# A change to a kernel

A Trainium2 kernel in raw Bass. Each change is traced through the code before it is run; then its result is given, and at the end why.

## The inputs

From the reference program:

~~~python
D_MODEL = 1024
BATCH = 1
SEQ = 256
DEPTH = 1
CHUNK = 64
Q_BLOCK = 128
EPS = 1e-6
FOX_HEADS = 4
FOX_DIM = 128
GDN_HEADS = 4
GDN_DK = 128
GDN_DV = 128
GDN_CONV = 4
SB_HEADS = 4
SB_DIM = 128
MEM_TOKENS = 256
MEM_HEADS = 4
MEM_DIM = 128
D_FF = 2816
FFN_CONV = 3
N_BRANCH = 3
FOX_W = FOX_HEADS * FOX_DIM
GDN_KW = GDN_HEADS * GDN_DK
GDN_VW = GDN_HEADS * GDN_DV
SB_W = SB_HEADS * SB_DIM
MEM_W = MEM_HEADS * MEM_DIM
IN_SPLITS = (
    FOX_W, FOX_W, FOX_W, FOX_HEADS,
    GDN_KW, GDN_KW, GDN_VW, GDN_HEADS, GDN_HEADS, GDN_VW,
    SB_W, SB_W, SB_W,
    N_BRANCH * D_MODEL,
)
N_IN = sum(IN_SPLITS)
D_MIX = D_MODEL
N_ATTN_HEADS = 8
ATTN_HEAD_DIM = 64
D_ATTN = N_ATTN_HEADS * ATTN_HEAD_DIM
D_POOL = D_MIX - D_ATTN
POOL_WINDOWS = (2, 4, 8, 16)
N_POOL_GROUPS = len(POOL_WINDOWS)
POOL_GROUP_DIM = D_POOL // N_POOL_GROUPS
D_IN = 3 * D_ATTN + D_POOL
MOBA_BLOCK = 256
MOBA_TOPK = 3
Q_CHUNK = 32
N_MEM = 256
XA_HEADS = 4
XA_HEAD_DIM = D_MODEL // XA_HEADS
def setup_inputs(seed=0):
    out = dict(first_inputs(seed))
    for name, value in second_inputs(seed + 1).items():
        if name != "x":
            out[name + "_2"] = value
    return out
def setup_inputs(seed=0):
    import zlib
    import numpy as np
    out = dict(_drawn_inputs(seed))
    spreads = {}
    factors = {'norm_mix': 3.277,
     'fox_qnorm': 8.0,
     'fox_knorm': 8.0,
     'gdn_onorm': 6.936,
     'gate_bias': 8.0,
     'norm_xq': 8.0,
     'norm_mem': 8.0,
     'mq_norm': 8.0,
     'mk_norm': 8.0,
     'norm_ffn': 12.602,
     'ffn_conv_b': 24.774,
     'ffn1_pre_g_2': 64.0,
     'ffn1_post_g_2': 64.0,
     'mix_pre_g_2': 48.081,
     'pool_scale_2': 56.432,
     'mix_post_g_2': 54.945,
     'xa_pre_g_2': 8.0,
     'mem_g_2': 6.633,
     'xa_post_g_2': 63.22,
     'ffn2_pre_g_2': 64.0,
     'ffn2_post_g_2': 64.0}
    for name, (base, spread) in spreads.items():
        noise = np.random.default_rng([zlib.crc32(name.encode()), seed]).standard_normal(out[name].shape)
        drawn = base * np.exp(spread * noise) if base else spread * noise
        out[name] = __import__('jax').numpy.asarray(drawn.astype(out[name].dtype))
    for name, factor in factors.items():
        out[name] = (out[name] * factor).astype(out[name].dtype)
    return out
~~~

## The kernel

This version passes the check below. Parts that the changes do not touch are left out, as marked.

~~~python
from contextlib import ExitStack
import numpy as np
import concourse.bass as bass
from concourse import mybir
F32 = mybir.dt.float32
F32R = mybir.dt.float32r
ALU = mybir.AluOpType
ACT = mybir.ActivationFunctionType
AX_X = mybir.AxisListType.X
P = 128
T = 256
NT = T // P
D = 1024
KD = D // P
HD = 128
NH = 4
# ... lines 17 to 43 left out
def param_columns():
    col, n = {}, 0
    for name, rows in [("norm_mix", 8), ("norm_xq", 8), ("norm_mem", 8), ("norm_ffn", 8), ("ffn1_pre_g_2", 8),
                       ("mix_pre_g_2", 8), ("xa_pre_g_2", 8), ("mem_g_2", 8), ("ffn2_pre_g_2", 8),
                       ("gdn_conv", 48), ("fox_qnorm", 1), ("fox_knorm", 1), ("gdn_onorm", 1),
# ... lines 49 to 52 left out
    n = 128
    for name, rows in [("ffn_conv", 3 * 2 * KF), ("ffn_conv_b", 2 * KF), ("gate_bias", 24), ("pool_scale_2", 4)]:
        col[name] = n
        n += rows
# ... lines 57 to 63 stand in the diff
         "g_vb": 1.0, "l_mask": 1.7, "l_u": 0.9, "l_t": 0.45, "l_uc": 0.63, "l_xc": 0.62, "l_x": 0.9, "l_upd": 0.65, "g_uw": 1.8, "g_u": 0.6, "g_w": 0.63,
         "g_bc": 0.9, "g_egc": 0.63, "g_qg": 0.6, "r_ws": 0.9, "r_vn": 0.6, "r_o": 2.6, "r_oc": 0.63, "r_s": 1.1,
         ("sc", "fox"): 1.3, ("sm", "fox"): 1.25, ("ex", "fox"): 0.9, ("pn", "fox"): 0.85, ("pt", "fox"): 0.67,
         ("pc", "fox"): 0.5, ("pv", "fox"): 0.65, ("oc", "fox"): 0.35,
# ... lines 68 to 76 left out
BEHIND = {"nd": "nr", "nh": "nt", "cv_add": "cv_mul", "cv_silu": "cv_add", "yl": "yh", "mixh": "mix", "mixl": "mixh",
          "hn_sum": "hn_sq"}
def low(c, part=1):
    return ("lo", c) if c else (("lo", 0, 0), ("low_right",))[part]
class Plan:
    def __init__(self):
        self.steps, self.number, self.engine = [], {}, {}
        self.count = {"pe": 0, "act": 0, "dve": 0, "pool": 0}
        self.clock, self.ended = {"pe": 0.0, "act": 0.0, "dve": 0.0, "pool": 0.0}, {}
# ... lines 86 to 113 left out
    def take(self, user, banks, reader):
        self.bank_wait[user] = [r for r in dict.fromkeys(self.bank_read.get(b) for b in banks) if r]
        for b in banks:
            self.bank_read[b] = reader
def build_chunks(w):
# ... lines 119 to 121 left out
    def cols(name, c0, x, banks, evac, **k):
        out.append(dict(kind="A", srcs=[((0, 256), kpn(w[name][:, c0:c0 + 256]))], x=x, banks=banks, evac=evac, **k))
# ... lines 124 to 127 left out
    def wide(name, c0, x, evac, banks=None, **k):
        out.append(dict(kind="W", srcs=[((0, 256), kpn(w[name][:, c0:c0 + 256]))], x=x, banks=banks or two_banks(), evac=evac, **k))
    def vals(name, c0, x, evac, banks=None, halves=(0, 1), **k):
        banks = banks or two_banks()
        for half in halves:
            out.append(dict(kind="V", half=half, srcs=[((0, 512), kpn(w[name][512 * half:512 * half + 512, c0:c0 + 512]))],
                            x=x, banks=banks, evac=evac if half else None, **k))
# ... lines 135 to 138 left out
                            x=x, banks=base if type(base) is tuple else tuple(range(base, base + 4)), evac=evac if nth == n - 1 else None, name=name))
    win = "w_in"
    for i in range(6):
        cols(win, GQ + 256 * i, "x", (2 + i % 2,), "conv", i=i)
# ... lines 143 to 150 stand in the diff
            wide(win, c0 + 256 * i, "x", "add", to=what, i=i)
    vals(win, SV, "x", "vcopy", to="sv")
    for i in range(2):
        wide(win, GZ + 256 * i, "x", "add", to="gz", i=i)
    for i in range(12):
        wide(win, GATES + 256 * i, "x", "add", to="gate", i=i)
# ... lines 157 to 162 left out
    for i in range(2):
        wide("w_mkv", 256 * i, "m1", "add", ((2, 3), (0, 1))[i], to="mk", i=i)
    for i in range(2):
        wide("w_mq", 256 * i, "x", "add", ((2, 3), (0, 1))[i], to="mq", i=i)
    vals("w_mkv", 512, "m1", "vcopy", (2, 3), to="mv")
    def xa_k(i, banks=None):
        wide("xa_wkv_2", 256 * i, "m2", "add", banks, to="xk", i=i)
    def xa_v(i, banks=None):
        vals("xa_wkv_2", 1024 + 512 * i, "m2", "vcopy", banks, to="xv%d" % i)
# ... lines 172 to 192 left out
    win = "w_in_2"
# ... lines 194 to 206 left out
    for ch in out[-2:]:
        ch["by_token"] = True
    first = len(out)
    ffn(2, "ffn2_w_gate_2", "ffn2_w_up_2", "ffn2_w_down_2", 0, "post", 4)
    out[first]["by_token"] = True
    for c in out:
        c.setdefault("name", "")
        c.setdefault("by_token", False)
    return out
def build_plan(chunks):
    pl = Plan()
    pl.chunks = chunks
# ... lines 219 to 224 left out
    def input_of(step):
        engine, name, *args = step
        if name == "hn_sum" and args[0] == "mk0":
            return pl.ended.get(("nl", "norm_xq", KD - 1), 1e9)
        if name == "sc" and args == ["mem", 1]:
# ... lines 230 to 235 stand in the diff
            return pl.ended.get(("heads_apart",), 1e9)
# ... lines 237 to 242 stand in the diff
            if to and ch.get("to") == to and ch.get("i") == i and ch["evac"]:
                return pl.ended.get(("copy" if i is None else "add", c), 1e9)
        return 0.0
    def fits(chain):
        link_ = chain[0]
        ready_ = finished.get(id(chain), 0.0)
# ... lines 249 to 255 left out
    def low_part(force=False):
        if pending and (force or not side or pl.ended["hi", pending[0]] <= max(pl.clock["dve"], pl.clock["pe"]) + LATE):
            pl.add("dve", "lo", pending.pop())
    def hook(force=False):
        chosen = [chain for chain in side if chain and (force or fits(chain))]
        links = [chain.pop(0) for chain in chosen]
        for i in range(max((len(link_) for link_ in links), default=0)):
            for chain, link_ in zip(chosen, links):
                if i < len(link_) and not callable(link_[i]):
                    finished[id(chain)] = place(link_[i], finished.get(id(chain), 0.0))
# ... lines 266 to 422 left out
        pl.ready[c], pl.ready[last_] = ready["y5", chunks[c]["j"]], ready["y5", chunks[last_]["j"]]
        pl.ready[gate_], pl.fresh[gate_], ready["x"] = [], ("nl2", name), None
        pl.norm_base[name] = base
# ... lines 426 to 480 left out
    def fill_and_turn(c, name, base):
# ... lines 482 to 485 left out
        if chunks[c]["evac"] == "vcopy":
            pl.add("act", "copy", c)
        else:
            pl.add("dve", "add", c)
    def norm_turn(name, base, into="x", beside={}, js=None):
        pl.norm_base[name] = base
        for j, ks in enumerate(turns(name)):
# ... lines 493 to 496 left out
            for step in beside.get(j, ()):
# ... lines 498 to 502 left out
    def hn(*jobs):
        links = [[("act", "hn_sq", jobs[0])]]
        for n, job in enumerate(jobs):
# ... lines 506 to 511 stand in the diff
             [("pe", "g_turn", t), ("act", "g_kb", t), ("dve", "g_vb", t)]]
        c += [[("pool", "l_mask", t, 0), ("pe", "l_u", t, 0), ("dve", "l_upd", t, 0)]]
        for l in range(1, LEVELS):
# ... lines 515 to 545 left out
    pl.add("dve", "params_c")
# ... lines 547 to 562 left out
    a += hn("gq0", "gk0", "gq1", "gk1")
    for t in range(2):
        a += gdn(t)
    a += hn("go0", "go1")
    side.append(a)
# ... lines 568 to 574 stand in the diff
    c += 2
    b += heads_of("fox", list(range(NH)))
    if not any(chain is b for chain in side):
        side.append(b)
# ... lines 579 to 585 left out
    if not any(chain is b for chain in side):
# ... lines 587 to 725 left out
def two_blocks_kernel(nc, w, out):
# ... lines 727 to 729 left out
    with ExitStack() as fixed:
        def sb(name, shape, dt=F32, stack=fixed):
            return stack.enter_context(nc.sbuf_tensor(name, shape, dt))
# ... lines 733 to 735 left out
        x = sb("x_tok", [P, NT, D])
        xhl = sb("xhl", [P, KD, 2, T], F32R)
        xh, xl = xhl[:, :, 0, :], xhl[:, :, 1, :]
        ident = sb("ident", [P, P])
# ... lines 740 to 742 left out
        small = sb("small", [P, 64])
        eps = small[:, 0:1]
        ms = small[:, 32:34]
        msb = small[:, 54:56]
        eb = small[:, 56:58]
        rn = small[:, 34:36]
        fbias, alog, dtb, ealog = (small[0:4, 36 + i:37 + i] for i in range(4))
# ... lines 750 to 755 stand in the diff
        r1 = ExitStack()
        sbm = sb("sbm", [P, P], stack=r1)
        sba = sb("sba", [P, P], stack=r1)
# ... lines 759 to 767 left out
        sq_ = sb("sq_", [P, NH, T], stack=r1)
        fq_ = sb("fq_", [P, NH, T], stack=r1)
        gq_ = sb("gq_", [P, NH, T], stack=r1)
        gates = sb("gates", [P, 24, T], stack=r1)
        gcols = sb("gcols", [P, NT, 3, 4], stack=r1)
        r1a = ExitStack()
        fk_ = sb("fk_", [P, NH, T], stack=r1a)
        sk_ = sb("sk_", [P, NH, T], stack=r1a)
        fv_ = sb("fv_", [P, NT, 512], stack=r1a)
        sv_ = sb("sv_", [P, NT, 512], stack=r1a)
        S1 = sb("S1", [P, 512], stack=r1a)
        PT1 = sb("PT1", [P, 512], stack=r1a)
# ... lines 780 to 782 left out
        gM, gAT, gX, gY, gU, gMs0, gMs1, gKb, gVb, gKt, gS = (
            sb(nm, [P, NH, P], stack=r1a) for nm in
            ("gM", "gAT", "gX", "gY", "gU", "gMs0", "gMs1", "gKb", "gVb", "gKt", "gS"))
# ... lines 786 to 797 left out
        gain = sb("gain", [P, D], stack=r2p)
        m2hl = sb("m2hl", [P, KD, 2, T], F32R, stack=r2p)
        m2h, m2l = m2hl[:, :, 0, :], m2hl[:, :, 1, :]
        xk_ = sb("xk_", [P, KD, T], stack=r2p)
        xv_ = sb("xv_", [P, NT, D], stack=r2p)
        r2 = ExitStack()
        mk_ = sb("mk_", [P, NH, T], stack=r2)
# ... lines 805 to 808 left out
        mq_ = sb("mq_", [P, NH, T], stack=r2)
# ... lines 810 to 823 left out
        qk_ = sb("qk_", [P, KD, T], stack=r5)
# ... lines 825 to 830 left out
        win = sb("win", [P, 2, T], stack=r5)
# ... lines 832 to 856 left out
        banks = fixed.enter_context(nc.psum_tensor("banks", [P, 8, 512], F32))
        def bank(i):
            return banks[:, i, :]
        def sem(name):
            return fixed.enter_context(nc.semaphore(name))
        pe_done, act_done, dve_done, pool_done = (sem(s) for s in ("pe_done", "act_done", "dve_done", "pool_done"))
# ... lines 863 to 866 left out
        act_link, dve_link, pool_link = sem("act_link"), sem("dve_link"), sem("pool_link")
        def at(name, *args):
            return plan.number[(name, *args)]
# ... lines 870 to 883 left out
        def chunk_of(to, i):
            return max(c for c, ch in enumerate(chunks)
                       if (ch.get("to") == to or ch["evac"] == to) and (i is None or ch.get("i") == i))
# ... lines 887 to 889 left out
        def run(e, engine, steps):
            n = 0
            for eng, name, args in plan.steps:
# ... lines 893 to 896 left out
                steps[name](*args)
# ... lines 898 to 905 left out
        xs1 = gates[:, 16:24, :].rearrange("p a b -> p (a b)").rearrange("p (t d) -> p t d", t=NT)
        BOTH = {"x": xhl, "m1": mhl, "m2": m2hl}
        XHL = {"x": (xh, xl), "m1": (mh, ml), "m2": (m2h, m2l), "ym": (y2h, y2l), "y5": (y5h, y5l),
               "h0": (hh, hl), "h1": (hh, hl), "h2": (hh, hl)}
        for br in range(3):
            XHL[f"y{br}"] = (ybh[br], ybl[br])
# ... lines 912 to 918 stand in the diff
        HN = {}
        for i in range(2):
            s = slice(2 * i, 2 * i + 2)
# ... lines 922 to 932 stand in the diff
        def lane(kind, h):
            l = 1 if kind == "fox" else h % 2
            s, pt = {"fox": (S1, PT1), "mem": (S2[l], PT2[l])}.get(kind, (S5[l], PT5[l]))
            return s, pt, 4 + 2 * l, 5 + 2 * l, nmx[l], rsm[l], rrc[l]
# ... lines 937 to 945 left out
        def values(kind, h):
            return {"fox": lambda: fv_[:, :, h * HD:(h + 1) * HD], "mem": lambda: mv_[:, :, h * HD:(h + 1) * HD],
# ... lines 948 to 950 left out
        def per_head(t):
            return t.rearrange("p (h e) -> p h e", h=NH)
# ... lines 953 to 956 left out
        def _(sp):
            sp.dma_start(x[:, :, :], w["x"].rearrange("(t p) d -> p t d", p=P)).then_inc(x_in, 16)
            sp.dma_start(prow, w["params"].rearrange("(j r) c -> r j c", r=P)).then_inc(par_in, 16)
            for c, ch in enumerate(chunks):
# ... lines 961 to 967 left out
                for (a, b), src in ch["srcs"]:
                    dst = raw[c % RING][:, 0:src.shape[1] * width(ch)].rearrange("p (k n) -> p k n", n=width(ch))
                    sp.dma_start(dst[:, :, a:b], src).then_inc(raw_in[c % RING], 16)
# ... lines 971 to 975 left out
            sp.wait_ge(out_done, 16 * 2 * NT)
        @block.gpsimd
        def _(pool):
            linked = [0]
            def link(ins):
                linked[0] += 1
                ins.then_inc(pool_link, 1)
                pool.wait_ge(pool_link, linked[0])
# ... lines 984 to 986 left out
            def consts():
# ... lines 988 to 990 left out
                pool.memset(eps, EPS).then_inc(pool_done, 1)
# ... lines 992 to 1025 left out
            def l_mask(t, l):
# ... lines 1027 to 1033 left out
                pool.tensor_tensor(gMs[l % 2][:, :, :], gM[:, :, :], level(l).unsqueeze(1).to_broadcast([P, NH, P]),
                                   ALU.mult).then_inc(pool_done, 1)
            def mem_load():
                pool.wait_ge(pe_done, at("mm", chunk_of("gated", 1) - 4, 1))
                pool.dma_start(memx[:, :, :], w["mem"].rearrange("(t p) d -> p t d", p=P)).then_inc(mem_in, 16)
                pool.memset(small[:, 60:61], 0.0).then_inc(pool_done, 1)
            def gain_load(i):
# ... lines 1041 to 1045 left out
                pool.dma_start(gain[:, :], w[name].to_broadcast([P, D])).then_inc(gains_in, 16)
                pool.memset(small[:, 61:62], 0.0).then_inc(pool_done, 1)
            def mem2_load():
                pool.wait_ge(dve_done, at("nd", "norm_mem", 1))
                pool.dma_start(memx[:, :, :], w["mem_2"].rearrange("(t p) d -> p t d", p=P)).then_inc(mem2_in, 16)
                pool.memset(small[:, 62:63], 0.0).then_inc(pool_done, 1)
# ... lines 1052 to 1063 left out
            def pl_win(g):
                pool.wait_ge(dve_done, at("add", chunk_of("pin", g // 2)))
# ... lines 1066 to 1077 left out
        def _(pe):
# ... lines 1079 to 1093 left out
            def multiply(c, part, quarters):
# ... lines 1095 to 1103 left out
                for t in () if ch["kind"] == "R" or 0 not in quarters else (part,):
                    for step in plan.bank_wait.get(("mm", c, t), []):
# ... lines 1106 to 1158 left out
                else:
                    if ch["name"] == "w_out" and part == 0:
                        pe.wait_ge(dve_done, at("mixl", ch["j"]))
                    for half in quarters:
                        by_token = ch["last"] or ch["by_token"]
                        t, q = (part, half) if by_token else (half, part)
                        for step in plan.bank_wait.get(("mm", c, half), []) if part == 0 else []:
# ... lines 1166 to 1175 left out
            def nt(name, j):
                src = xs1 if name == "norm_mix" else xs
# ... lines 1178 to 1197 left out
            def rows0p():
                pe.wait_ge(dve_done, at("rows0"))
                for i in range(3):
                    ins = pe.matmul(bank(4 + i // 2)[0:4, (i % 2) * T:(i % 2 + 1) * T], ident[0:12, 4 * i:4 * i + 4], R12,
                                    start=True, stop=True)
                ins.then_inc(pe_done, 1)
            def rows6():
                pe.wait_ge(dve_done, at("rows5"))
                pe.wait_ge(dve_done, at("params_c"))
                for t in range(NT):
                    for j, row in enumerate((BETA, BEGC, ETAIL)):
                        o = (t * 3 + j) * 4
                        ins = pe.transpose(bank(4)[:, o:o + 4], row[:, t * P:(t + 1) * P], ident[0:4, 0:4])
                ins.then_inc(pe_done, 1)
            def hn_sum(job):
                dst, sq, rr, b, *_ = HN[job]
                pe.wait_ge(act_done, at("hn_sq", job))
                if job[:2] == "mk":
                    pe.wait_ge(dve_done, at("nl", "norm_xq", KD - 1))
                if job == "go0":
                    pe.wait_ge(dve_done, at("r_s", 1))
# ... lines 1219 to 1224 stand in the diff
                for n in range(4):
                    o = 512 * i + n * P
                    ins = pe.matmul(bank(5)[:, 4 * i + n:4 * i + n + 1], xv_[:, 0, o:o + P], ones[:, 0:1], start=True, stop=True)
                ins.then_inc(pe_done, 1)
            def g_dec(t):
# ... lines 1230 to 1236 left out
                pe.matmul(per_head(bank(4)), gdec[:, s], picks[:, :, s], start=True, stop=True).then_inc(pe_done, 1)
            def g_kk(t):
                pe.wait_ge(dve_done, at("g_mask", t))
                pe.wait_ge(dve_done, at("hn_mul", "gk1"))
# ... lines 1241 to 1305 left out
            def sc(kind, h):
                s_, pt_, b, *_ = lane(kind, h)
                p = before(kind, h)
                if p is not None and kind in AHEAD:
                    pe.wait_ge(*((dve_done, at("sm", kind, p)) if kind in ("fox", "moba") else (act_done, at("ex", kind, p))))
                elif p is not None:
                    pe.wait_ge(act_done, at("oc", kind, p))
# ... lines 1313 to 1320 stand in the diff
                    pe.wait_ge(dve_done, at("hn_mul", "mk0"))
                    if h:
                        pe.wait_ge(dve_done, at("hn_mul", "mk1"))
                elif kind == "moba":
                    pe.wait_ge(dve_done, at("add", chunk_of("qk", 2 + h // 4)))
                else:
                    pe.wait_ge(dve_done, at("add", chunk_of("xq", h)))
                for t in range(NT):
                    q = slice(t * P, (t + 1) * P)
                    o, keys = bank(b)[:, span(kind, t)], slice(0, (t + 1) * P)
                    if kind == "fox":
                        scores, decay = (fq_[:, h, q], fk_[:, h, keys]), (fdec[:, q], picks[:, h, keys])
                        for i, (a, v) in enumerate((decay, scores) if t else (scores, decay)):
                            ins = pe.matmul(o, a, v, start=(i == 0), stop=(i == 1))
                    elif kind == "mem":
                        ins = pe.matmul(o, mq_[:, h, q], mk_[:, h, :], start=True, stop=True)
                    elif kind == "moba":
                        r = slice(64 * (h % 2), 64 * (h % 2) + 64)
                        ins = pe.matmul(o, qk_[r, h // 2, q], qk_[r, 4 + h // 2, keys], start=True, stop=True)
                    else:
                        for k in range(2):
                            ins = pe.matmul(o, qk_[:, 2 * h + k, q], xk_[:, 2 * h + k, :], start=(k == 0), stop=(k == 1))
# ... lines 1343 to 1365 left out
            def pv(kind, h):
# ... lines 1367 to 1369 left out
                if kind in ("mem", "xa", "moba", "fox"):
                    pe.wait_ge(act_done, at("copy", chunk_of({"mem": "mv", "xa": "xv1", "moba": "bv", "fox": "fv"}[kind], None)))
# ... lines 1372 to 1383 left out
            def z_s(h):
                if h:
                    pe.wait_ge(act_done, at("z_oc", h - 1))
                else:
                    pe.wait_ge(act_done, at("oc", "fox", NH - 1))
                    pe.wait_ge(dve_done, at("add", chunk_of("sk", 1)))
                pe.matmul(bank(6)[:, 0:T], sk_[:, h, 0:P], sq_[:, h, :], start=True, stop=True)
                pe.matmul(bank(6)[:, T:T + P], sk_[:, h, P:T], sq_[:, h, P:T], start=True, stop=True).then_inc(pe_done, 1)
            def z_rc(h):
# ... lines 1393 to 1397 left out
                pe.matmul(bank(7)[:, P:T], ones[:, :], PT1[:, T:T + P], start=False, stop=True).then_inc(pe_done, 1)
            def z_o(h):
                pe.wait_ge(act_done, at("z_x", h))
                pe.wait_ge(act_done, at("copy", chunk_of("sv", None)))
                pe.matmul(bank(6)[:, 0:T], sv_[:, 0, h * HD:(h + 1) * HD], S1[:, 0:T], start=True, stop=False)
                pe.matmul(bank(6)[:, P:T], sv_[:, 1, h * HD:(h + 1) * HD], S1[:, T:T + P], start=False, stop=True).then_inc(pe_done, 1)
# ... lines 1404 to 1413 left out
        def _(act):
            linked = [0]
            def link(ins):
                linked[0] += 1
                ins.then_inc(act_link, 1)
                act.wait_ge(act_link, linked[0])
            nc.scalar.preload_act_table_set(LOG_EXP)
            def tables(phase):
                ins = nc.scalar.preload_act_table_set(LOG_EXP)
                act.activation(small[:, 59:60], eps, ACT.Copy).then_inc(act_done, 1)
            def hi(c, part=None):
# ... lines 1425 to 1427 left out
                act.activation(columns(whi, c, part), columns(raw, c, part), ACT.Copy).then_inc(act_done, 1)
            def ns(name, t, h=None):
                src, junk = NORM[name][0], (xs1 if name == "norm_mix" else xs)
# ... lines 1431 to 1445 left out
                act.activation(junk[:, t, s], src[:, t, s], ACT.Square, accum_out=(msb if h else ms)[:, t:t + 1]).then_inc(act_done, 1)
# ... lines 1447 to 1453 left out
            def root(t, sum_, bias):
                link(act.activation(rn[:, t:t + 1], sum_[:, t:t + 1], ACT.Ln, bias=bias, scale=1.0 / D))
                act.activation(rn[:, t:t + 1], rn[:, t:t + 1], ACT.Exp, scale=-0.5).then_inc(act_done, 1)
            def nh(name, j):
                act.wait_ge(pe_done, at("nt", name, j))
                act.wait_ge(dve_done, at("params_c"))
# ... lines 1460 to 1468 left out
            def rows2():
# ... lines 1470 to 1474 left out
                act.activation(E2, E2, ACT.Ln, bias=1.0).then_inc(act_done, 1)
            def rows4():
                act.wait_ge(dve_done, at("rows3"))
                act.activation(EGC, gc[:, :], ACT.Exp)
                act.activation(ETAIL, TAIL, ACT.Exp).then_inc(act_done, 1)
            def cv_mul(c):
# ... lines 1481 to 1483 left out
                for m in range(2):
                    ins = act.activation(dst[:, 2 * (i % 2) + m, :], bank(chunks[c]["banks"][0])[:, m * T:(m + 1) * T], ACT.Copy,
                                         scale=pcolumn("gdn_conv", 3 * 12 + 2 * i + m))
# ... lines 1487 to 1492 left out
            def copy(c):
                ch = chunks[c]
                act.wait_ge(pe_done, at("mm", c, 1))
                for t in range(NT):
                    ins = act.activation(TO[ch["to"]][:, t, :], bank(ch["banks"][t]), ACT.Copy)
                ins.then_inc(act_done, 1)
            def gzs():
                act.wait_ge(dve_done, at("add", chunk_of("gz", 1)))
                act.activation(gz_[:, :, :], gz_[:, :, :], ACT.Silu)
                nc.scalar.preload_act_table_set(LOG_EXP)
                act.activation(small[:, 59:60], eps, ACT.Copy).then_inc(act_done, 1)
            def gsig(br):
                g = gates[:, 8 * br:8 * br + 8, :]
                act.wait_ge(dve_done, at("add", chunk_of("gate", 11)))
                for f in range(8):
                    ins = act.activation(g[:, f, :], g[:, f, :], ACT.Sigmoid, bias=pcolumn("gate_bias", 8 * br + f))
                ins.then_inc(act_done, 1)
            def hn_sq(job):
                dst, sq, rr, b, *_ = HN[job]
                if job[0] in "fm":
                    act.wait_ge(dve_done, at("add", chunk_of(job[:2], int(job[2]))))
                act.activation(mat(sq), dst, ACT.Square).then_inc(act_done, 1)
            def hn_r(job):
                dst, sq, rr, b, g, inv, f, gate = HN[job]
                act.wait_ge(pe_done, at("hn_sum", job))
                if job in HN_BEFORE:
# ... lines 1519 to 1524 stand in the diff
            def q_r():
                act.wait_ge(pe_done, at("q_sum", 1))
                link(act.activation(q_root, bank(5)[:, 0:8], ACT.Ln, bias=eps, scale=1.0 / HD))
                act.activation(q_root, q_root, ACT.Exp, scale=-0.5).then_inc(act_done, 1)
            def g_exp(t):
                act.wait_ge(dve_done, at("g_mask", t))
                act.activation(gM[:, :, :], gM[:, :, :], ACT.Exp)
                act.activation(gAT[:, :, :], gAT[:, :, :], ACT.Exp).then_inc(act_done, 1)
            def g_kb(t):
                act.wait_ge(pe_done, at("g_turn", t))
                act.wait_ge(dve_done, at("rows7"))
                for h in range(NH):
                    act.activation(gKb[:, h, :], bank(4)[:, h * P:(h + 1) * P], ACT.Copy, scale=gcols[:, t, 1, h:h + 1])
                    ins = act.activation(gKt[:, h, :], bank(4)[:, h * P:(h + 1) * P], ACT.Copy, scale=gcols[:, t, 2, h:h + 1])
                ins.then_inc(act_done, 1)
            def l_uc(t, l):
                act.wait_ge(pe_done, at("l_u", t, l))
                act.activation(gU[:, :, :], per_head(bank(4)), ACT.Copy).then_inc(act_done, 1)
            def g_w(t):
                act.wait_ge(pe_done, at("g_uw", t))
                act.activation(gU[:, :, :], per_head(bank(5)), ACT.Copy).then_inc(act_done, 1)
            def g_egc(t):
                act.wait_ge(pe_done, at("g_bc", t))
                act.activation(gX[:, :, :], per_head(bank(4)), ACT.Exp).then_inc(act_done, 1)
            def r_oc(t):
                act.wait_ge(pe_done, at("r_o", t))
                act.activation(gq_[:, :, t * P:(t + 1) * P], per_head(bank(5)), ACT.Copy).then_inc(act_done, 1)
            def ex(kind, h):
# ... lines 1553 to 1557 left out
                src = s_ if kind in ("fox", "moba") else bank(b)
                for t in range(NT):
                    ins = act.activation(s_[:, span(kind, t)], src[:, span(kind, t)], ACT.Exp, bias=nm[:, t:t + 1],
                                         scale=q_root[:, 2 * h + t:2 * h + t + 1] if kind == "mem" else f, accum_out=rs[:, t:t + 1])
                ins.then_inc(act_done, 1)
            def pc(kind, h):
# ... lines 1564 to 1568 left out
                act.activation(pt_[:, 0:n], bank(b)[:, 0:n], ACT.Copy).then_inc(act_done, 1)
            def oc(kind, h):
# ... lines 1571 to 1576 left out
                elif kind == "moba":
                    r = slice(64 * (h % 2), 64 * (h % 2) + 64)
                    ins = act.activation(y5h[r, h // 2, :], bank(b)[r, 0:T], ACT.Copy)
                else:
                    ins = act.activation(y5h[:, 2 * h:2 * h + 2, :], bank(b).rearrange("p (a b) -> p a b", a=2), ACT.Copy)
                ins.then_inc(act_done, 1)
            def z_e(h):
# ... lines 1584 to 1588 left out
                f = float(HD) ** -0.5
                n = T + P
                act.activation(S1[:, 0:n], bank(6)[:, 0:n], ACT.Copy, scale=f)
                link(act.activation(PT1[:, 0:n], bank(6)[:, 0:n], ACT.Abs, scale=f))
                link(act.activation(PT1[:, 0:n], PT1[:, 0:n], ACT.Exp, scale=-1.0))
                act.activation(PT1[:, 0:n], PT1[:, 0:n], ACT.Ln, bias=1.0).then_inc(act_done, 1)
            def z_x(h):
                act.wait_ge(dve_done, at("z_w", h))
                act.activation(S1[:, 0:T + P], S1[:, 0:T + P], ACT.Exp).then_inc(act_done, 1)
            def z_oc(h):
                act.wait_ge(pe_done, at("z_o", h))
# ... lines 1600 to 1606 stand in the diff
            def mixh(q):
                act.wait_ge(dve_done, at("mix", q))
                act.activation(xh[:, 2 * q:2 * q + 2, :], gates[:, 2 * q:2 * q + 2, :], ACT.Copy).then_inc(act_done, 1)
            def ca(i):
# ... lines 1611 to 1614 left out
                for a, c in enumerate((cg, cu)):
                    for m in range(2):
                        f = a * KF + 2 * i + m
                        ins = act.activation(CA[i % 2][:, a, m * T:(m + 1) * T], bank(chunks[c]["banks"][0])[:, m * T:(m + 1) * T],
                                             ACT.Identity, scale=pcolumn("ffn_conv", 2 * 2 * KF + f), bias=pcolumn("ffn_conv_b", f))
# ... lines 1620 to 1631 left out
            def fh(f, i):
                act.wait_ge(dve_done, at("fm", f, i))
                act.activation(hh[:, 2 * i:2 * i + 2, :], mat(SG[i % 2]), ACT.Copy).then_inc(act_done, 1)
# ... lines 1635 to 1653 left out
        def _(dve):
            linked = [0]
            def link(ins):
                linked[0] += 1
                ins.then_inc(dve_link, 1)
                dve.wait_ge(dve_link, linked[0])
# ... lines 1660 to 1662 left out
            def params_c():
# ... lines 1664 to 1666 left out
                dve.tensor_scalar(gsc, pcolumn("fox_qnorm"), float(HD) ** -0.5, None, ALU.mult).then_inc(dve_done, 1)
            def nd(name, t, h=None):
                dst, s = xs1 if name == "norm_mix" else xs, half_of(h)
                dve.wait_ge(act_done, at("nr", name, t))
                dve.tensor_scalar(dst[:, t, s], NORM[name][0][:, t, s], rn[:, t:t + 1], None, ALU.mult).then_inc(dve_done, 1)
            def first_half(t):
                dve.tensor_scalar(eb[:, t:t + 1], ms[:, t:t + 1], 1.0 / D, EPS, ALU.mult, ALU.add).then_inc(dve_done, 1)
# ... lines 1674 to 1679 left out
            def nl(name, k):
                dve.wait_ge(act_done, at("nh", name, turn_of(name, k)))
                _, h_, l_ = NORM[name]
                dve.scalar_tensor_tensor(l_[:, k, :], turned(name, k), pcolumn(name, k), h_[:, k, :], ALU.mult, ALU.subtract).then_inc(dve_done, 1)
# ... lines 1684 to 1689 left out
            def rows0():
                dve.wait_ge(pe_done, at("mm", chunk_of("rows", None), 1))
                dve.tensor_copy(R12, bank(chunks[chunk_of("rows", None)]["banks"][0])[0:12, 0:T]).then_inc(dve_done, 1)
            def rows1():
# ... lines 1694 to 1697 left out
                dve.tensor_scalar(W2[:, 0, :], bank(5)[0:4, 0:T], fbias, -1.0, ALU.add, ALU.mult).then_inc(dve_done, 1)
# ... lines 1699 to 1717 left out
            def rows5():
                dve.wait_ge(act_done, at("rows4"))
                dve.tensor_tensor(BEGC, BETA, EGC, ALU.mult).then_inc(dve_done, 1)
# ... lines 1721 to 1724 left out
            def heads_apart():
                dve.wait_ge(pool_done, at("consts2"))
                for first, row in ((32, cf), (64, gc)):
                    ins = dve.tensor_tensor(picks[first:first + 4, :, :], sel, row.unsqueeze(1).to_broadcast([4, NH, T]), ALU.mult)
                ins.then_inc(dve_done, 1)
            def cv_add(c):
# ... lines 1731 to 1733 left out
                for s in (1, 2, 3):
                    for m in range(2):
                        d = dst[:, 2 * (i % 2) + m, s:T]
                        ins = dve.scalar_tensor_tensor(d, bank(chunks[c]["banks"][0])[:, m * T:(m + 1) * T - s],
                                                       pcolumn("gdn_conv", (3 - s) * 12 + 2 * i + m), d, ALU.mult, ALU.add)
# ... lines 1739 to 1744 stand in the diff
                ins = dve.scalar_tensor_tensor(dst, dst, g if g is not None else f, mat(rr), ALU.mult, ALU.mult)
                if gate is not None:
                    dve.wait_ge(act_done, at("gzs"))
                    link(ins)
                    ins = dve.tensor_tensor(dst, dst, gate, ALU.mult)
                ins.then_inc(dve_done, 1)
            def g_mask(t):
                dve.wait_ge(pe_done, at("g_dec", t))
                dec = per_head(bank(4))
                dve.tensor_tensor(gM[:, :, :], dec, gda[:, :].unsqueeze(1).to_broadcast([P, NH, P]), ALU.add)
                dve.scalar_tensor_tensor(gAT[:, :, :], dec, -1.0, gdat[:, :].unsqueeze(1).to_broadcast([P, NH, P]),
                                         ALU.mult, ALU.add).then_inc(dve_done, 1)
            def g_m(t):
# ... lines 1758 to 1760 left out
                dve.tensor_tensor(gAT[:, :, :], per_head(bank(5)), gAT[:, :, :], ALU.mult)
                link(dve.tensor_tensor(gM[:, :, :], per_head(bank(4)), gM[:, :, :], ALU.mult))
                for h in range(NH):
                    ins = dve.scalar_tensor_tensor(gM[:, h, :], gM[:, h, :], gcols[:, t, 0, h:h + 1], strict[:, :], ALU.mult, ALU.mult)
# ... lines 1765 to 1770 left out
            def l_upd(t, l):
                if l == 0:
# ... lines 1773 to 1776 left out
                    dve.tensor_tensor(gY[:, :, :], eye, per_head(bank(4)), ALU.subtract).then_inc(dve_done, 1)
                else:
                    dve.wait_ge(pe_done, at("l_x", t, l))
                    dve.tensor_tensor(gY[:, :, :], gY[:, :, :], per_head(bank(4)), ALU.subtract).then_inc(dve_done, 1)
            def l_xc(t, l):
                dve.wait_ge(pe_done, at("l_t", t, l))
                dve.tensor_copy(gX[:, :, :], per_head(bank(5))).then_inc(dve_done, 1)
            def g_u(t):
                dve.wait_ge(pe_done, at("g_uw", t))
                dve.wait_ge(pool_done, at("l_mask", t, LEVELS - 1))
                dve.tensor_copy(gM[:, :, :], per_head(bank(4))).then_inc(dve_done, 1)
            def g_qg(t):
                dve.wait_ge(act_done, at("g_egc", t))
                s = slice(t * P, (t + 1) * P)
                dve.tensor_tensor(gq_[:, :, s], gq_[:, :, s], gX[:, :, :], ALU.mult).then_inc(dve_done, 1)
            def r_vn(t):
                dve.wait_ge(pe_done, at("r_ws", t))
                dve.tensor_tensor(gMs0[:, :, :], gM[:, :, :], per_head(bank(4)), ALU.subtract).then_inc(dve_done, 1)
# ... lines 1795 to 1859 left out
            def yl_(br):
                dve.wait_ge(act_done, at("yh", br))
                dve.tensor_tensor(ybl[br][:, :, :], (fq_, gq_, sq_)[br][:, :, :], ybh[br][:, :, :], ALU.subtract).then_inc(dve_done, 1)
# ... lines 1863 to 1883 left out
            def post0(c, t, h=None):
# ... lines 1885 to 1889 left out
                dve.scalar_tensor_tensor(xs[:, t, s], row_banks(c, t)[:, s], f, gain[:, s], ALU.mult, ALU.mult).then_inc(dve_done, 1)
            def post2(c, t, h=None):
                dve.wait_ge(act_done, at("post_r", c, t))
                s = half_of(h)
                dve.scalar_tensor_tensor(x[:, t, s], xs[:, t, s], rn[:, t:t + 1], x[:, t, s], ALU.mult, ALU.add).then_inc(dve_done, 1)
# ... lines 1895 to 1909 left out
            def add(c):
# ... lines 1911 to 1915 left out
                dve.tensor_reduce(TO[ch["to"]][:, i:i + 2, :], halves(c), AX_X, ALU.add).then_inc(dve_done, 1)
            def ga(f, i):
# ... lines 1918 to 1921 left out
                dve.tensor_reduce(mat(CA[i % 2][:, 0, :]), halves(c), AX_X, ALU.add).then_inc(dve_done, 1)
            def ua(f, i):
                c = pair(f, i)[1]
                dve.wait_ge(pe_done, at("mm", c, 1))
                dve.tensor_reduce(mat(CA[i % 2][:, 1, :]), halves(c), AX_X, ALU.add).then_inc(dve_done, 1)
            def fm(f, i):
                dve.wait_ge(act_done, at("fs", f, i))
                dve.tensor_tensor(SG[i % 2][:, :], SG[i % 2][:, :], CA[i % 2][:, 1, :], ALU.mult).then_inc(dve_done, 1)
# ... lines 1930 to 1965 left out
~~~

## The check

Each version is built for the chip and then run in the instruction-level simulator with its race detector on. The run must end, and the outputs must be finite and agree with the reference within bounds. A version can fail by a data race, a semaphore race, a deadlock, NaN or inf, wrong values, a read of memory that it has not written, or a refusal by the build. The simulator fills memory that was never written with NaN and refuses most reads of bytes that still belong to an earlier tile.

## Change 1, to the kernel above

~~~diff
--- before.py
+++ after.py
@@ -57,7 +57,7 @@
     return col, first, n
 ROUGH = {"lo": 2.29, "hi": 1.92, "add": 1.23, "copy": 1.2, "cv_mul": 0.9, "cv_add": 2.2, "cv_silu": 0.63, "gated": 1.35,
          "ns": 1.06, "nr": 0.42, "nd": 0.66, "nh": 0.95, "nl": 0.48, "resid": 1.22, "gsig": 4.6, "gzs": 4.0, "tables": 1.5,
-         "hn_sum": 0.86, "hn_sq": 0.63, "hn_r": 1.3, "hn_mul": 0.75,
+         "tn_sq": 1.26, "tn_red": 1.4, "tn_r": 0.5, "tn_mul": 1.35, "tn_t": 0.88, "tn_e": 1.26, "hn_sum": 0.86, "hn_sq": 0.63, "hn_r": 1.3, "hn_mul": 0.75,
          "rows0": 0.41, "rows0p": 1.3, "rows1": 1.3, "rows2": 2.4, "rows3": 3.4, "rows3b": 2.0, "rows4": 0.9, "rows5": 0.42, "rows6": 0.5,
          "rows7": 0.7, "heads_apart": 2.2,
          "g_dec": 0.86, "g_mask": 1.3, "g_exp": 1.25, "g_kk": 1.8, "g_m": 2.4, "g_turn": 1.8, "g_kb": 2.0,
@@ -143,8 +143,7 @@
     out.append(dict(kind="S", srcs=[((0, 8), kpn(w[win][:, GB:GB + 8])), ((8, 12), kpn(w[win][:, FF:FF + 4])),
                                     ((12, P), kpn(w[win][:, GZ:GZ + P - 12]))], x="x", banks=(2,), evac="rows"))
     for what, c0 in (("fq", FQ), ("fk", FK)):
-        for i in range(2):
-            wide(win, c0 + 256 * i, "x", "add", to=what, i=i)
+        vals(win, c0, "x", "vcopy", to=what)
     vals(win, FV, "x", "vcopy", to="fv")
     for what, c0 in (("sq", SQ), ("sk", SK)):
         for i in range(2):
@@ -230,6 +229,8 @@
             return max(pl.ended.get(("q_r",), 1e9), pl.ended.get(("hn_mul", "mk1"), 1e9))
         if name == "sc" and args == ["mem", 0]:
             return max(pl.ended.get(("hn_mul", "mk0"), 1e9), pl.ended.get(("q_sq", 1), 1e9))
+        if name == "tn_t":
+            return pl.ended.get(("hn_mul", "gk1"), 1e9)
         if name == "rows0p":
             return pl.ended.get(("rows0",), 1e9)
         if name == "g_dec":
@@ -237,6 +238,7 @@
         to, i = {"hn_sq": (str(args[0])[:2], int(str(args[0])[2:] or 0)) if name == "hn_sq" else None,
                  "q_sq": ("mq", args[0]) if name == "q_sq" else None,
                  "sc": {"mem": ("mq", args[1] // 2), "moba": ("qk", 2 + args[1] // 4), "xa": ("xq", args[1])}.get(args[0]) if name == "sc" else None,
+                 "tn_sq": (args[0], None) if name == "tn_sq" else None,
                  "pv": ({"moba": "bv", "fox": "fv", "mem": "mv", "xa": "xv1"}[args[0]], None) if name == "pv" else None,
                  "z_s": ("sk", 1), "z_o": ("sv", None)}.get(name) or (None, None)
         for c, ch in enumerate(chunks):
@@ -506,6 +508,9 @@
             links.append([("pe", "hn_sum", job), ("act", "hn_r", job), ("dve", "hn_mul", job)]
                          + [("act", "hn_sq", after) for after in jobs[n + 1:n + 2]])
         return links
+    def token_norm(m):
+        return [[("act", "tn_sq", m), ("dve", "tn_red", m), ("act", "tn_r", m)], [("dve", "tn_mul", m)],
+                [("pe", "tn_t", m), ("act", "tn_e", m)]]
     def gdn(t):
         c = [[("pe", "g_dec", t), ("dve", "g_mask", t), ("act", "g_exp", t)],
              [("pe", "g_kk", t), ("dve", "g_m", t)],
@@ -568,7 +573,7 @@
     for _ in range(4):
         mm(c)
         c += 1
-    b += hn("fq0", "fq1", "fk0", "fk1")
+    b += token_norm("fq") + token_norm("fk")
     side.append(b)
     mm(c)
     mm(c + 1)
@@ -750,6 +755,7 @@
         per_gate = small[0:4, 36:39]
         gsc = small[:, 40:41]
         msc, q_root = small[:, 1:2], small[:, 24:32]
+        token_root = small[:, 8:16]
         nmx = [small[:, 42:44], small[:, 44:46]]
         rsm = [small[:, 46:48], small[:, 48:50]]
         rrc = [small[:, 50:52], small[:, 52:54]]
@@ -912,7 +918,9 @@
         NORM = {"norm_mix": (x, xh, xl), "norm_xq": (x, xh, xl), "norm_ffn": (x, xh, xl), "norm_mem": (memx, mh, ml),
                 "ffn1_pre_g_2": (x, xh, xl), "mix_pre_g_2": (x, xh, xl), "xa_pre_g_2": (x, xh, xl),
                 "ffn2_pre_g_2": (x, xh, xl), "mem_g_2": (memx, m2h, m2l)}
-        TO = {"fq": fq_, "fk": fk_, "sq": sq_, "sk": sk_, "mk": mk_, "mq": mq_, "qk": qk_, "xk": xk_, "xq": qk_,
+        def by_token(t):
+            return t[:, :, :].rearrange("p h t -> p (h t)").rearrange("p (a b) -> p a b", a=NT)
+        TO = {"fq": by_token(fq_), "fk": by_token(fk_), "sq": sq_, "sk": sk_, "mk": mk_, "mq": mq_, "qk": qk_, "xk": xk_, "xq": qk_,
               "pin": pin, "gz": gz_, "gate": gates, "fv": fv_, "sv": sv_, "mv": mv_, "bv": bv_, "xv0": xv_[:, :, 0:512], "xv1": xv_[:, :, 512:1024]}
         def pcolumn(name, i=0):
             return pcol[:, COL[name] + i:COL[name] + i + 1]
@@ -922,11 +930,9 @@
             HN[f"gq{i}"] = (gq_[:, s, :], gKb, gVb, 7, None, 1.0, float(HD) ** -0.5, None)
             HN[f"gk{i}"] = (gk_[:, s, :], gKb, gVb, 7, None, 1.0, 1.0, None)
             HN[f"go{i}"] = (gq_[:, s, :], gKb, gVb, 4, pcolumn("gdn_onorm"), 1.0 / HD, 1.0, gz_[:, s, :])
-            HN[f"fq{i}"] = (fq_[:, s, :], S1, PT1, 6, gsc, 1.0 / HD, 1.0, None)
-            HN[f"fk{i}"] = (fk_[:, s, :], S1, PT1, 6, pcolumn("fox_knorm"), 1.0 / HD, 1.0, None)
             HN[f"mk{i}"] = (mk_[:, s, :], S2[i], PT2[i], 4 + 2 * i, msc, 1.0 / HD, 1.0, None)
         HN_BEFORE = {}
-        for jobs in (("gq0", "gk0", "gq1", "gk1", "go0", "go1"), ("fq0", "fq1", "fk0", "fk1")):
+        for jobs in (("gq0", "gk0", "gq1", "gk1", "go0", "go1")):
             HN_BEFORE |= dict(zip(jobs[1:], jobs))
         FACTOR = {"fox": 1.0, "mem": 1.0, "moba": 64.0 ** -0.5, "xa": 256.0 ** -0.5}
         SLOPE = [2.0 ** (-(h + 1)) for h in range(8)]
@@ -1219,6 +1225,17 @@
                 elif job in HN_BEFORE:
                     pe.wait_ge(dve_done, at("hn_mul", HN_BEFORE[job]))
                 pe.matmul(bank(b), ones[:, :], flat(sq[:]), start=True, stop=True).then_inc(pe_done, 1)
+            def tn_t(m):
+                pe.wait_ge(dve_done, at("tn_mul", m))
+                if m == "fq":
+                    pe.wait_ge(dve_done, at("hn_mul", "gk1"))
+                else:
+                    pe.wait_ge(act_done, at("tn_e", "fq"))
+                src = TO[m]
+                for t in range(NT):
+                    for h in range(NH):
+                        ins = pe.transpose(bank(6 + t)[:, h * P:(h + 1) * P], src[:, t, h * P:(h + 1) * P], ident[:, :])
+                ins.then_inc(pe_done, 1)
             def q_sum(i):
                 pe.wait_ge(act_done, at("q_sq", i))
                 pe.wait_ge(dve_done, at("nl", "norm_xq", KD - 1))
@@ -1313,8 +1330,7 @@
                     if kind != "fox":
                         pe.wait_ge(dve_done, at("ol", kind, p))
                 if kind == "fox":
-                    pe.wait_ge(dve_done, at("hn_mul", "fk1"))
-                    pe.wait_ge(dve_done, at("hn_mul", "gk1"))
+                    pe.wait_ge(act_done, at("tn_e", "fk"))
                     pe.wait_ge(dve_done, at("heads_apart"))
                 elif kind == "mem":
                     pe.wait_ge(dve_done, at("add", chunk_of("mq", h // 2)))
@@ -1519,6 +1535,23 @@
                     act.wait_ge(dve_done, at("hn_mul", HN_BEFORE[job]))
                 link(act.activation(flat(rr[:]), bank(b), ACT.Ln, bias=eps, scale=inv))
                 act.activation(flat(rr[:]), flat(rr[:]), ACT.Exp, scale=-0.5).then_inc(act_done, 1)
+            def tn_sq(m):
+                act.wait_ge(act_done, at("copy", chunk_of(m, None)))
+                if m == "fk":
+                    act.wait_ge(dve_done, at("tn_red", "fq"))
+                act.activation(S1[:, :], TO[m][:, 0, :], ACT.Square)
+                act.activation(PT1[:, :], TO[m][:, 1, :], ACT.Square).then_inc(act_done, 1)
+            def tn_r(m):
+                act.wait_ge(dve_done, at("tn_red", m))
+                link(act.activation(token_root, token_root, ACT.Ln, bias=eps, scale=1.0 / HD))
+                act.activation(token_root, token_root, ACT.Exp, scale=-0.5).then_inc(act_done, 1)
+            def tn_e(m):
+                act.wait_ge(pe_done, at("tn_t", m))
+                act.wait_ge(dve_done, at("params_c"))
+                gain = gsc if m == "fq" else pcolumn("fox_knorm")
+                for t in range(NT):
+                    ins = act.activation((fq_ if m == "fq" else fk_)[:, :, t * P:(t + 1) * P], per_head(bank(6 + t)), ACT.Copy, scale=gain)
+                ins.then_inc(act_done, 1)
             def q_sq(i):
                 act.wait_ge(dve_done, at("add", chunk_of("mq", i)))
                 act.activation(mat(xv_[:, 0, 512 * i:512 * i + 512]), mq_[:, 2 * i:2 * i + 2, :], ACT.Square).then_inc(act_done, 1)
@@ -1600,7 +1633,7 @@
                 act.activation(sq_[:, h, :], bank(6)[:, 0:T], ACT.Copy).then_inc(act_done, 1)
             def yh(br):
                 act.wait_ge(pe_done, at("z_o", NH - 1))
-                act.wait_ge(dve_done, at("hn_mul", "fk1"))
+                act.wait_ge(act_done, at("tn_e", "fk"))
                 if br == 1:
                     act.wait_ge(dve_done, at("hn_mul", "go1"))
                 act.activation(ybh[br][:, :, :], (fq_, gq_, sq_)[br][:, :, :], ACT.Copy).then_inc(act_done, 1)
@@ -1739,6 +1772,16 @@
                     if s < 3:
                         link(ins)
                 ins.then_inc(dve_done, 1)
+            def tn_red(m):
+                dve.wait_ge(act_done, at("tn_sq", m))
+                if m == "fk":
+                    dve.wait_ge(dve_done, at("tn_mul", "fq"))
+                dve.tensor_reduce(token_root[:, 0:4], per_head(S1[:, :]), AX_X, ALU.add)
+                dve.tensor_reduce(token_root[:, 4:8], per_head(PT1[:, :]), AX_X, ALU.add).then_inc(dve_done, 1)
+            def tn_mul(m):
+                dve.wait_ge(act_done, at("tn_r", m))
+                v = TO[m].rearrange("p a (h e) -> p (a h) e", h=NH)
+                dve.tensor_tensor(v, v, token_root.unsqueeze(2).to_broadcast([P, NT * NH, P]), ALU.mult).then_inc(dve_done, 1)
             def hn_mul(job):
                 dst, sq, rr, b, g, inv, f, gate = HN[job]
                 dve.wait_ge(act_done, at("hn_r", job))
~~~

### Trace

1. Hunks in order.
- ROUGH: durations for tn_sq, tn_red, tn_r, tn_mul, tn_t and tn_e.
- build_chunks: fq and fk go from two `wide` each to one `vals` each.
- input_of: rules for tn_t (hn_mul gk1) and tn_sq (the copy).
- New `token_norm(m)` gives three links; chain b uses it in place of `hn("fq0", ...)`.
- `token_root = small[:, 8:16]`.
- TO: fq_ and fk_ seen as [128, 2, 512].
- HN drops the fq and fk jobs; the HN_BEFORE loop is left with one tuple.
- PE: tn_t into banks 6 and 7; sc fox waits on tn_e fk instead of two hn_mul.
- ACT: tn_sq, tn_r and tn_e on S1, PT1, token_root, fq_, fk_. yh waits on tn_e fk.
- DVE: tn_red, tn_mul.

2. Chunk counts. Before: 2 + 2 wide chunks. After: halves 0 and 1 for fq, the same for fk, so again 4, and `for _ in range(4): mm(c)` still covers them. `to` is set on both halves and evac only on the second. `chunk_of("fq", None)` takes the max, which is the second half, and that one has the copy. The input_of search requires `ch["evac"]` and i None, so it returns `("copy", c)`. This agrees.

3. Shapes. fq_ is [128, 4, 256], flat 1024, viewed as a=2, b=512. copy writes 512 per t from one bank of 512 fp32. tn_sq: S1 and PT1 are [P, 512] and take t=0 and t=1. tn_red: per_head gives [P, 4, 128], reduced to 4 columns at 0:4 and 4:8. tn_mul: `p a (h e) -> p (a h) e` puts index 4a+h first, which matches those columns. The broadcast is [P, 8, 128]. All these agree.

4. Does tn_e overwrite fq_ before PE has read it? Its output `fq_[:, :, 0:128]` covers parts of both token halves in the flat layout. tn_e waits on tn_t, whose increment sits on the eighth transpose. The Trainium skill's tensor engine page says matmuls complete in program order, so all eight reads are done. The gain is per partition after the turn, where partitions are head dimensions, so gsc and fox_knorm are applied correctly. Output is 4-byte, bank 6+t holds 4x128 fp32 = 2 KiB.

5. Is reuse of S1, PT1 and token_root ordered between fq and fk? tn_sq fk waits on tn_red fq. tn_red fk waits on tn_mul fq, which read token_root. tn_r links Ln to Exp. tn_t fk waits on tn_e fq before rewriting banks 6 and 7. Fox's later use of S1 follows sc, which waits on tn_e fk. These are closed by printed waits.

6. Bank 7 was the gq/gk bank. tn_t fq waits on `hn_mul gk1`, which follows the hn_r reader. The same wait stands for the one removed from sc, since tn_e fk follows it. Whether columns 8:16 of small have another owner stands partly in omitted lines; the printed slices (0, 1, 24 onward) do not overlap them.

7. The HN_BEFORE loop reads `for jobs in (("gq0", "gk0", "gq1", "gk1", "go0", "go1")):`. Is this one tuple of jobs or the bare tuple? There is no comma after the inner parenthesis, so the outer pair only groups. The loop runs over six strings. First trip: jobs = "gq0", `zip("q0", "gq0")` gives q->g, 0->q. Second: "gk0" gives k->g, 0->k. Last: "go1" gives o->g, 1->o. The dictionary has keys q, 0, k, 1, o and never "gk0", "gq1", "gk1", "go0" or "go1". No Python error is raised.

8. Consequence: `elif job in HN_BEFORE` in hn_sum and `if job in HN_BEFORE` in hn_r are false for every job. The waits on hn_mul of the previous job vanish on both PE and ACT.

9. Is anything left to order gq0 and gk0? All g jobs use sq = gKb, rr = gVb. ACT order: hn_sq gq0, hn_r gq0, hn_sq gk0, hn_r gk0. hn_sum gk0 waits on hn_sq gk0, which is behind hn_r gq0 on ACT, so the bank 7 rewrite is after its read. hn_sq gk0 rewrites gKb after hn_r gq0 had waited for hn_sum gq0, so gKb is safe as well.

10. gVb: hn_mul gq0 on DVE reads `mat(rr)` = gVb after waiting on hn_r gq0. hn_r gk0 on ACT writes gVb by Ln and Exp after waiting only on hn_sum gk0. That PE step waits only on hn_sq gk0, and the printed hn_sq waits on DVE only for jobs starting with f or m. So no printed line of this chain places hn_mul gq0's read before hn_r gk0's write. The same holds for gk0/gq1, gq1/gk1 and go0/go1.

11. Can another instruction close it by chance? A chunk's matmul on PE, or another ACT step, may wait for a DVE step issued after that hn_mul, and the counters are cumulative. The plan interleaves chunks between links, so some pairs may be ordered that way. That depends on the planned placement, much of it in omitted lines. Four pairs must each be covered, including the late go0 to go1. hn_mul go0 moreover still reads gVb alongside later gating. Coverage of all four is not guaranteed by any printed line.

12. Would values fail first? Timing usually lets a short multiply finish before the next sum and Ln, so values may survive, but the detector looks for ordering. A deadlock is not suggested: removed waits only loosen, and tn_sq is placed only after its copy has ended unless forced.

13. Weighing: the token-norm path itself holds. The fault is the missing comma, which removes the write-after-read guard on gVb between DVE hn_mul and ACT hn_r. The forecast is a data race on gVb; the only escape is incidental ordering through other steps for all pairs.

Verdict before the run: it fails with a data race (chance of passing: 14 in 100).

### Result

The version failed with a data race.

~~~text
RaceCondition: Single-core race (core 0)
WRITE(gVb) without proper synchronization with prior op READ(gVb) which is DVE instruction #71, but this WRITE is only synchronized with DVE instructions through #70.
Prior Instruction I-10005 : DVE TensorScalarPtr wait:S[act_done]>=36 out=[dt.float32@gq__set:[[1024, 128], [1, 512]]] in=[dt.float32@gq__set:[[1024, 128], [1, 512]], 0.08838834764831845, dt.float32@gVb_set:[[512, 128], [1, 512]]] op0=AluOpType.mult reverse0=False op1=AluOpType.mult reverse1=False apply_transpose=False is_tensor_scalar_addr=False is_scalar_tensor_tensor=True is_tensor_tensor_scan=False negate_second_output=False  update:S[dve_done]++1
Current Instruction I-8092 : ACT Activation wait:S[pe_done]>=34 out=[dt.float32@gVb_set:[[512, 128], [1, 512]]] in=[dt.float32@banks_set+3584:[[4096, 128], [1, 512]], dt.float32@small_set:[[64, 128], [1, 1]], 1, 0] func=ActivationFunctionType.Ln  update:S[act_link]++1
~~~

## Trying a fix

Steps 7 and 10 found this. DVE #71, scaling `gq_` from offset 0 by 0.0883 and reading gVb, is `hn_mul` gq0. The ACT Ln from bank 7 (offset 3584), waiting only on pe_done>=34, is `hn_r` gk0. The one-job tuple needs its comma, restoring both lost waits.

~~~diff
--- before.py
+++ after.py
@@ -933,5 +933,5 @@
             HN[f"mk{i}"] = (mk_[:, s, :], S2[i], PT2[i], 4 + 2 * i, msc, 1.0 / HD, 1.0, None)
         HN_BEFORE = {}
-        for jobs in (("gq0", "gk0", "gq1", "gk1", "go0", "go1")):
+        for jobs in (("gq0", "gk0", "gq1", "gk1", "go0", "go1"),):
             HN_BEFORE |= dict(zip(jobs[1:], jobs))
         FACTOR = {"fox": 1.0, "mem": 1.0, "moba": 64.0 ** -0.5, "xa": 256.0 ** -0.5}
~~~

With the comma the loop runs once over six jobs, so `HN_BEFORE["gk0"]` is "gq0" again, and `hn_r` waits for DVE #71 before its Ln writes gVb; the later pairs get the same wait. No count or space changes. The remaining risk is a second fault in the token path hidden so far, such as another owner of `small[:, 8:16]` in left-out lines or a forced placement. Printed waits cover the rest, so a pass is likely. Chance of passing: 84 in 100.

The patched version passed the check.

The pass confirms that the comma gives the jobs their waits back and that no second fault was hidden in this check; the patched version was not run on a chip. It cures the fault and adds no order beyond what stood before the change. It gives up only the unguarded overlap and keeps the token norm whole. "The one-job tuple" is false: the inner tuple holds six jobs, and the missing comma belongs to the outer one.

## Why change 1 failed

The rule comes from the message: a write needs synchronization with the prior read of the same bytes, here a DVE read and an ACT write. In the kernel before the change the loop held two tuples, so the comma between them made the outer pair a tuple, and `act.wait_ge(dve_done, at("hn_mul", HN_BEFORE[job]))` was emitted.

The Trainium skill's architecture overview calls unsynchronised access by independent engines a real hazard. A chip could overwrite gVb under the multiply; whether timing would save it was not tested.

The trace in hindsight. The forecast was right, by the true cause. Steps 7, 8 and 10 decided it. Step 11 holds a false statement: "hn_mul go0 moreover still reads gVb alongside later gating". Only the first instruction reads `mat(rr)`; the gating `dve.tensor_tensor(dst, dst, gate, ALU.mult)` reads dst and gate, after `link(ins)`. The step's doubt about incidental ordering rested on left-out placement; the message settles it for the reported pair. The patched version's pass supports step 6's reading of `small[:, 8:16]` and the token path of steps 2 to 5 in the simulator.

To carry over. When a change shortens a Python loop over tuples to a single tuple, check that the trailing comma remains and write out the resulting dictionary keys, since a lookup that silently misses can drop cross-engine waits.
